# A change to a kernel

A Trainium2 kernel in raw Bass. Each change is traced through the code before it is run; then its result is given, and at the end why.

## The inputs

From the reference program:

~~~python
D_MODEL = 1024
BATCH = 1
SEQ = 1024
DEPTH = 1
HEAD_DIM = 64
MIX_WIDTH = D_MODEL
A_WIDTH = MIX_WIDTH // 2
A_Q_HEADS = A_WIDTH // HEAD_DIM
A_KV_HEADS = A_Q_HEADS // 4
A_GROUP = A_Q_HEADS // A_KV_HEADS
A_KV_WIDTH = A_KV_HEADS * HEAD_DIM
WINDOW = 128
BLOCK = 128
SPAN = BLOCK + 2 * WINDOW
B_WIDTH = MIX_WIDTH - A_WIDTH
B_HEADS = B_WIDTH // (2 * HEAD_DIM)
B_VDIM = 2 * HEAD_DIM
ROPE_THETA = 10000.0
EPS = 1e-6
SCALE = 1.0 / math.sqrt(HEAD_DIM)
NEG = -1e30
IN_SIZES = (A_WIDTH, A_KV_WIDTH, A_KV_WIDTH, A_WIDTH, B_WIDTH, B_WIDTH, B_WIDTH, B_WIDTH)
IN_WIDTH = sum(IN_SIZES)
IN_SPLITS = tuple(int(v) for v in np.cumsum(IN_SIZES)[:-1])
kernel_name = "hymba_swa_sink_diffattn_adaln_encoder"
_drawn_inputs = setup_inputs
def setup_inputs(seed: int = 0) -> dict:
    key = jax.random.key(seed)
    ks = jax.random.split(key, 20)
    f32 = jnp.float32
    nrm = lambda k, shape, s: jax.random.normal(k, shape, f32) * s
    L = DEPTH
    return {
        "x": nrm(ks[0], (BATCH, SEQ, D_MODEL), 1.0),
        "c": nrm(ks[1], (BATCH, D_MODEL), 1.0),
        "positions": (jnp.arange(SEQ, dtype=jnp.int32)[None, :]
                      + jax.random.randint(ks[2], (BATCH, 1), 0, 4096, dtype=jnp.int32)),
        "w_ada": nrm(ks[3], (L, D_MODEL, 3 * D_MODEL), D_MODEL ** -0.5),
        "b_ada": nrm(ks[4], (L, 3 * D_MODEL), 0.02),
        "norm_gain": 1.0 + nrm(ks[5], (L, D_MODEL), 0.05),
        "w_in": nrm(ks[6], (L, D_MODEL, IN_WIDTH), D_MODEL ** -0.5),
        "q_norm_a": 1.0 + nrm(ks[7], (L, HEAD_DIM), 0.05),
        "k_norm_a": 1.0 + nrm(ks[8], (L, HEAD_DIM), 0.05),
        "sink_a": nrm(ks[9], (L, A_Q_HEADS), 0.5),
        "q_norm_b": 1.0 + nrm(ks[10], (L, HEAD_DIM), 0.05),
        "k_norm_b": 1.0 + nrm(ks[11], (L, HEAD_DIM), 0.05),
        "lambda_q1": nrm(ks[12], (L, HEAD_DIM), 0.1),
        "lambda_k1": nrm(ks[13], (L, HEAD_DIM), 0.1),
        "lambda_q2": nrm(ks[14], (L, HEAD_DIM), 0.1),
        "lambda_k2": nrm(ks[15], (L, HEAD_DIM), 0.1),
        "subln_gain": 1.0 + nrm(ks[16], (L, B_VDIM), 0.05),
        "w_out": nrm(ks[17], (L, MIX_WIDTH, D_MODEL), MIX_WIDTH ** -0.5),
    }
def setup_inputs(seed=0):
    import zlib
    import numpy as np
    out = dict(_drawn_inputs(seed))
    spreads = {}
    factors = {'b_ada': 3.169,
     'norm_gain': 3.053,
     'q_norm_a': 8.0,
     'k_norm_a': 8.0,
     'sink_a': 8.0,
     'q_norm_b': 8.0,
     'k_norm_b': 8.0,
     'lambda_q1': 8.0,
     'lambda_k1': 6.333,
     'lambda_q2': 64.0,
     'lambda_k2': 8.0,
     'subln_gain': 3.91}
    for name, (base, spread) in spreads.items():
        noise = np.random.default_rng([zlib.crc32(name.encode()), seed]).standard_normal(out[name].shape)
        drawn = base * np.exp(spread * noise) if base else spread * noise
        out[name] = __import__('jax').numpy.asarray(drawn.astype(out[name].dtype))
    for name, factor in factors.items():
        out[name] = (out[name] * factor).astype(out[name].dtype)
    return out
~~~

## The kernel

This version passes the check below. Parts that the changes do not touch are left out, as marked.

~~~python
import numpy as np
from contextlib import ExitStack
import concourse.bass as bass
from concourse import mybir
F32 = mybir.dt.float32
F32R = mybir.dt.float32r
I32 = mybir.dt.int32
ACT = mybir.ActivationFunctionType
ALU = mybir.AluOpType
AXX = mybir.AxisListType.X
P = 128
S = 1024
D = 1024
HD = 64
NT = S // P
NK = D // P
CW = 512
HB = 4
HA = 8
GA = 2
NFULL = 6
NPROJ = (NFULL + 1) * NT
EPS = 1e-6
LAMBDA_INIT = 0.2
ROPE_THETA = 10000.0
MAGIC = 1.5 * 2.0 ** 23
PI_IN = 3.1415925
MASKED = -2.0 ** 100
def columns(parts):
    at, out = 0, {}
    for name, n in parts:
        out[name] = (at, at + n)
        at += n
    return out, at
PARAMS, N_PARAMS = columns((("gain", 4 * HD), ("gain_swapped", 4 * HD), ("sink", HA), ("subln", 2 * HD),
                            ("lambdas", 4 * HD), ("c", NK), ("b_shift", NK), ("b_scale", NK),
                            ("norm_gain", NK)))
CONSTS, N_CONSTS = columns((("identity", P), ("halves", HD), ("ones", P), ("band", 3 * P), ("inv_freq", HD // 2),
                            ("gain_scale", 4 * HD), ("swap_scale", 4 * HD)))
def two_pi_parts():
    rest, parts = 2 * np.pi, []
    for _ in range(3):
        step = 2.0 ** (np.floor(np.log2(rest)) - 8)
        parts.append(float(np.floor(rest / step) * step))
        rest -= parts[-1]
    return parts + [float(np.float32(rest))]
def hymba_kernel(nc, x, w_ada, w_in, w_kv, w_out, params, positions, b_gate, consts, out, debug=None):
    gates_dram = nc.dram_tensor("gates_dram", [S, D], F32, kind="Internal").ap()
    mem = ExitStack()
    def sb(name, shape, dt=F32):
        return mem.enter_context(nc.sbuf_tensor(name, shape, dt))
    def sem(name):
        return mem.enter_context(nc.semaphore(name))
    def phase_tensors(makers):
        with ExitStack() as scope:
            return [scope.enter_context(nc.sbuf_tensor(n, s, d)) for n, s, d in makers]
    with mem:
        cst = sb("cst", [P, N_CONSTS])
        par = sb("par", [P, N_PARAMS])
        ident_r = sb("ident_r", [P, P], F32R)
        gate_row = sb("gate_row", [P, D])
        small = sb("small", [P, 128])
        kv_a = sb("kv_a", [P, NT, 4 * HD])
        q_a = sb("q_a", [P, NT, HA * HD])
        def const(name):
            return cst[:, CONSTS[name][0]:CONSTS[name][1]]
        def param(name):
            return par[:, PARAMS[name][0]:PARAMS[name][1]]
        first = [("qk_b", [P, 2, NT, CW], F32), ("v_b", [P, NT, CW], F32)]
        (qk_b, v_b, h_hi, h_lo, w_hi, w_lo, w_raw, sq, rot, cos_sin, tab, stat) = phase_tensors(first + [
            ("h_hi", [P, NK, S], F32R), ("h_lo", [P, NK, S], F32R),
            ("w_hi", [P, NK, CW], F32R), ("w_lo", [P, NK, CW], F32R),
            ("w_raw", [P, 4, CW], F32), ("sq", [P, 2, CW], F32), ("rot", [P, 2, CW], F32),
            ("cos_sin", [P, 2, NT, HD // 2], F32), ("tab", [P, 2, NT, HD], F32),
            ("stat", [P, 4, NT, HA], F32)])
        hold, mod_acc = phase_tensors([("hold_qkv", [P, 3, NT, CW], F32), ("mod_acc", [P, 2 * D], F32)])
        (_, y_b, o_tb, prob, q1t, q2t, kt, q_st, k_st, v_hi, v_lo, at_hi, at_lo, bst) = phase_tensors([
            ("hold_qkv2", [P, 3, NT, CW], F32),
            ("y_b", [P, NT, CW], F32), ("o_tb", [P, 2, 2 * P], F32), ("prob", [P, 2, 2, S], F32),
            ("q1t", [P, 2, S], F32R), ("q2t", [P, 2, S], F32R), ("kt", [P, 2, S], F32R),
            ("q_st", [P, NT, 2, 3, HD], F32R), ("k_st", [P, NT, 2, 2, HD], F32R),
            ("v_hi", [P, NT, P], F32R), ("v_lo", [P, NT, P], F32R),
            ("at_hi", [P, NT, 2, 2 * P], F32R), ("at_lo", [P, NT, 2, 2 * P], F32R),
            ("bst", [P, 8, NT], F32)])
        lower = [("wo_hi", [P, NK, D], F32R), ("ka_st", [P, NT, GA, 2, HD], F32R), ("wo_raw", [P, 2, D], F32),
                 ("hold_yb", [P, NT, CW], F32), ("wo_lo", [P, NK, D], F32R)]
        (wo_hi, ka_st, wo_raw, _, wo_lo, prob_a, o_ta, qa_st, va_st, mask, kta, qa1, qa2, pt_hi, pt_lo,
         ast) = phase_tensors(lower + [
            ("prob_a", [P, 4, 3 * P], F32), ("o_ta", [P, GA, 4 * P], F32),
            ("qa_st", [P, HA, 3, HD], F32R), ("va_st", [P, 3, GA, 2, HD], F32R), ("mask", [P, 3 * P], F32R),
            ("kta", [P, GA, S], F32R), ("qa1", [P, 2, HA, P], F32R), ("qa2", [P, 2, HA, P], F32R),
            ("pt_hi", [P, GA, 3, 4 * P], F32R), ("pt_lo", [P, GA, 3, 4 * P], F32R),
            ("ast", [P, 2, 8, HA], F32)])
        (_, _, _, _, _, x_res, gates, y_cat, y_sq, yt_hi, yt_lo, o_out, cst3) = phase_tensors(
            [(n + "_", s, d) for n, s, d in lower] + [
            ("x_res", [P, 3, D], F32), ("gates", [P, 3, D], F32), ("y_cat", [P, 2, D], F32),
            ("y_sq", [P, CW], F32), ("yt_hi", [P, 2, NK, P], F32R), ("yt_lo", [P, 2, NK, P], F32R),
            ("o_out", [P, 2, D], F32), ("cst3", [P, 4, NT, HB], F32)])
        ps = [mem.enter_context(nc.psum_tensor(f"ps{i}", [P, 2, 512], F32)) for i in range(4)]
        acc = [ps[i // 2][:, i % 2, :] for i in range(4)]
        silu_c, scale_a, shift_b = small[:, 0:8], small[:, 8:16], small[:, 16:24]
        x_ssq, x_ms, x_std, x_rstd = (small[:, 24 + 8 * i:32 + 8 * i] for i in range(4))
        ones, neg_lam = small[:, 56:57], small[:, 57:58]
        lam_sum, lam_exp = small[:, 58:60], small[:, 60:62]
        pos_f = small[:, 72:80]
        neg_sink = small[:, 88:96]
        pos_i = small[:, 64:72].bitcast(I32)
        ada = qk_b[:, :, :, :].rearrange("p a t c -> p (a t c)").rearrange("p (s n) -> p s n", s=4)
        x_t = [v_b[:, :, :].rearrange("p t c -> p (t c)").rearrange("p (k s) -> p k s", k=NK // 2),
               q_a[:, :, :].rearrange("p t c -> p (t c)").rearrange("p (k s) -> p k s", k=NK // 2)]
        x_in = kv_a[:, :, :].rearrange("p t c -> p (t c)").rearrange("p (s n) -> p s n", s=2)
        gate_in = v_b[:, :, :].rearrange("p t c -> p (t c)").rearrange("p (s n) -> p s n", s=4)
        ang = sq[:, :, :].rearrange("p a c -> p (a c)")[:, 0:NT * HD // 2]
        ang_n, ang_r = (rot[:, i, 0:NT * HD // 2] for i in range(2))
        ang_c = sq[:, 1, 0:NT * HD // 2]
        load = sem("load")
        ada_in = [sem(f"ada_in{i}") for i in range(4)]
        ada_sum = sem("ada_sum")
        x_loaded = [sem(f"x_loaded{i}") for i in range(2)]
        x_squared, x_mean, x_root = sem("x_squared"), sem("x_mean"), sem("x_root")
        x_recip, x_normed, x_turned, x_kept = sem("x_recip"), sem("x_normed"), sem("x_turned"), sem("x_kept")
        setup_dve, setup_act, trig_step = sem("setup_dve"), sem("setup_act"), sem("trig_step")
# ... lines 123 to 142 left out
        a_qst, a_vst, a_qset, a_qt_act, a_qt_dve = (sem("a_qst"), sem("a_vst"), sem("a_qset"),
                                                    sem("a_qt_act"), sem("a_qt_dve"))
        a_qk, a_max, a_neg, a_exp, a_turn, a_hi, a_lo = (sem("a_qk"), sem("a_max"), sem("a_neg"), sem("a_exp"),
                                                         sem("a_turn"), sem("a_hi"), sem("a_lo"))
        a_pv, a_ot, a_back, a_y = sem("a_pv"), sem("a_ot"), sem("a_back"), sem("a_y")
        a_mask = sem("a_mask")
        a_sink, a_sink_exp, a_den = sem("a_sink"), sem("a_sink_exp"), sem("a_den")
# ... lines 150 to 159 left out
        ROPE0 = 2
        BANK0 = 1
        Y0 = 1
        def heads(ap, n):
            return ap.rearrange("p (h d) -> p h d", h=n)
        def wait_apart(name, engine, semaphore, value):
            engine.wait_ge(semaphore, value)
            if not isinstance(value, int):
                engine.sem_inc(carrier[name], 1)
        STEP0 = 6
        def steps(engine, step, after_exponentials):
            for s in range(STEP0):
                step(0, s, True)
            with engine.Fori(0, HB - 1) as h:
                for s in range(STEP0, STEP0 + NT):
                    step(h, s, True)
            for s in range(STEP0, STEP0 + NT):
                step(HB - 1, s, s < NT)
                if s == NT:
                    after_exponentials()
        def tile_steps(engine, step):
            def both(i0):
                for parity in range(2):
                    for s in range(4):
                        step(i0 + parity, parity, s)
            both(0)
            with engine.Fori(1, NT // 2 - 1) as half:
                both(half * 2)
            both(NT - 2)
            for s in range(4):
                step(NT, 0, s)
            step(NT + 1, 1, 0)
        def exists(i):
            return not isinstance(i, int) or 0 <= i < NT
        def n_keys(i):
            return 2 if isinstance(i, int) and i in (0, NT - 1) else 3
        def pair_before(i, s):
            return (i, s - 1) if s else (i - 1, 3)
        def head_q(h):
            return qk_b[:, 0, :, bass.ds(h * P, P)].rearrange("p t (c d) -> p t c d", c=2)
        def head_k(h):
            return qk_b[:, 1, :, bass.ds(h * P, P)].rearrange("p t (c d) -> p t c d", c=2)
        block = mem.enter_context(nc.Block())
        @block.sync
        def _(sp):
            sp.dma_start(par[:, :], params).then_inc(load, 16)
            sp.dma_start(cst[:, :], consts).then_inc(load, 16)
            sp.dma_start(pos_i, positions).then_inc(load, 16)
            for k in range(NK):
                if k >= 4:
                    sp.wait_ge(ada_sum, k - 3)
                sp.dma_start(ada[:, k % 4, :], w_ada[k * P:(k + 1) * P, 0:2 * D]).then_inc(ada_in[k % 4], 16)
                if k >= 2:
                    sp.wait_ge(x_turned, k - 1)
                sp.dma_start(x_in[:, k % 2, :], x[k * P:(k + 1) * P, :]).then_inc(x_loaded[k % 2], 16)
                if k < 4:
                    sp.dma_start(w_raw[:, k, :], w_in[k, :, :]).then_inc(w_loaded[k], 16)
            with sp.Fori(0, NFULL - 1) as ci:
                for k in range(4, 4 + NK):
                    sp.wait_ge(w_ready, ci * NK + k - 3)
                    sp.dma_start(w_raw[:, k % 4:k % 4 + 1, :],
                                 w_in[bass.ds(ci * NK + k, 1), :, :].rearrange("o p n -> p o n")
                                 ).then_inc(w_loaded[k % 4], 16)
# ... lines 223 to 229 left out
            for k in range(NK):
                if k >= 2:
                    sp.wait_ge(wo_split, 2 * (k - 1))
                sp.dma_start(wo_raw[:, k % 2, :], w_out[k * P:(k + 1) * P, :]).then_inc(wo_in[k % 2], 16)
            sp.wait_ge(a_y, NT)
            sp.dma_start(o_out[:, 0, :], b_gate.broadcast_to([P, D])).then_inc(bg_in, 16)
# ... lines 236 to 246 left out
        def _(pool):
# ... lines 248 to 261 left out
            def tables(g, m0):
                wait_apart("pool", pool, rope_done, ROPE0 + m0)
                gain = heads(param("gain"), 4)[:, bass.ds(g, 1), :].rearrange("p o (e d) -> p o e d", e=2)
                swap = heads(param("gain_swapped"), 4)[:, bass.ds(g, 1), :].rearrange("p o (e d) -> p o e d", e=2)
                for i, w in enumerate((gain, swap)):
                    for e in range(2):
                        dst = tab[:, i, :, :].rearrange("p t (e d) -> p t e d", e=2)[:, :, e, :]
                        pool.tensor_tensor(dst, cos_sin[:, i, :, :],
                                           w[:, :, e, :].broadcast_to([P, NT, HD // 2]),
                                           ALU.mult).then_inc(table_done, 1)
            def norm_chunk(ci, g, place, n_heads):
                tables(g, g * NT)
                wait_apart("pool", pool, table_done, 4 * g + 4)
                for t in range(NT):
                    wait_apart("pool", pool, bank_free[t % 4], 2 * ci + t // 4 + 1 + BANK0)
                    rope(place(t), n_heads, t, g * NT + t)
# ... lines 278 to 288 left out
            for k in range(NK):
                if k >= 4:
                    pool.wait_ge(gate_sum, k - 3)
                pool.dma_start(gate_in[:, k % 4, :], w_ada[k * P:(k + 1) * P, 2 * D:3 * D]
                               ).then_inc(gate_loaded[k % 4], 16)
            norm_chunk(5, 2, lambda t: q_a[:, t, :], HA)
            norm_chunk(6, 3, lambda t: kv_a[:, t, 0:2 * HD], GA)
            wait_apart("pool", pool, rope_done, ROPE0 + 4 * NT)
            for b in range(4):
# ... lines 298 to 300 left out
            def hi(dst, src, done):
                one = ones
                while len(one.shape) < len(src.shape):
                    one = one.unsqueeze(1)
                pool.tensor_tensor(dst, src, one.broadcast_to(list(src.shape)), ALU.mult).then_inc(done, 1)
            def lo(dst, src, high, done):
                pool.tensor_tensor(dst, src, high.bitcast(F32), ALU.subtract).then_inc(done, 1)
            def stage_high(h, c):
                if c == 0:
                    wait_apart("pool", pool, b_set, 6 * h)
                hi(q_st[:, :, c, 0, :], head_q(h)[:, :, c, :], b_stage)
                hi(q_st[:, :, c, 2, :], head_q(h)[:, :, c, :], b_stage)
                hi(k_st[:, :, c, 0, :], head_k(h)[:, :, c, :], b_stage)
            def stage_low(h):
                wait_apart("pool", pool, b_stage, 10 * h - 4)
                for c in range(2):
                    lo(q_st[:, :, c, 1, :], head_q(h)[:, :, c, :], q_st[:, :, c, 0, :], b_stage)
                    lo(k_st[:, :, c, 1, :], head_k(h)[:, :, c, :], k_st[:, :, c, 0, :], b_stage)
            def stage_v(h, half):
                r = slice(4 * half, 4 * half + 4)
                v = v_b[:, r, bass.ds(h * P, P)]
                hi(v_hi[:, r, :], v, b_v)
                wait_apart("pool", pool, b_v, 4 * h + 2 * half + 1)
                lo(v_lo[:, r, :], v, v_hi[:, r, :], b_v)
            def combine(h, s):
                wait_apart("pool", pool, b_small, 2 * (NT * h + s) + 2)
                pool.tensor_tensor(prob[:, 0, 1, :], prob[:, 0, 1, :],
                                   bst[:, 6, s % NT:s % NT + 1].broadcast_to([P, S]), ALU.mult
                                   ).then_inc(b_scaled, 1)
                wait_apart("pool", pool, b_scaled, 4 * h + s // 2 + 1)
                pool.tensor_tensor(prob[:, 0, 0, :], prob[:, 0, 0, :], prob[:, 0, 1, :], ALU.add
                                   ).then_inc(b_attn[0], 1)
            def between(h, more):
                combine(h, 6)
                combine(h, 8)
# ... lines 336 to 339 left out
                stage_v(h + 1, 1)
                if more:
                    stage_high(h + 2, 0)
                combine(h, 12)
                if more:
                    stage_high(h + 2, 1)
                    stage_low(h + 2)
# ... lines 347 to 356 left out
            between(HB - 2, False)
            ka = kv_a[:, :, 0:2 * HD].rearrange("p t (g d) -> p t g d", g=GA)
            for g in range(GA):
                hi(ka_st[:, :, g, 0, :], ka[:, :, g, :], a_kst)
            pool.wait_ge(a_kst, 2)
            for g in range(GA):
                lo(ka_st[:, :, g, 1, :], ka[:, :, g, :], ka_st[:, :, g, 0, :], a_kst)
            combine(HB - 1, 6)
            def stage_qa(i):
                if i >= 1:
                    pool.wait_ge(a_qset, 4 * i)
                else:
                    pool.wait_ge(b_set, 6 * HB)
                q = heads(q_a[:, i, :], HA)
                hi(qa_st[:, :, 0, :], q, a_qst)
                hi(qa_st[:, :, 2, :], q, a_qst)
                pool.wait_ge(a_qst, 3 * i + 1)
                lo(qa_st[:, :, 1, :], q, qa_st[:, :, 0, :], a_qst)
            def stage_va(i, g):
                if i >= 1:
                    pool.wait_ge(a_pv, 2 * i - 1 + g)
                k0 = max(i - 1, 0)
                v = kv_a[:, k0:k0 + n_keys(i), 2 * HD + g * HD:2 * HD + (g + 1) * HD]
                hi(va_st[:, 0:n_keys(i), g, 0, :], v, a_vst)
                pool.wait_ge(a_vst, 4 * i + 2 * g + 1)
                lo(va_st[:, 0:n_keys(i), g, 1, :], v, va_st[:, 0:n_keys(i), g, 0, :], a_vst)
            def split_wo(k):
                pool.wait_ge(wo_in[k % 2], 16 * (k // 2 + 1))
                hi(wo_hi[:, k, :], wo_raw[:, k % 2, :], wo_split)
                pool.wait_ge(wo_split, 2 * k + 1)
                lo(wo_lo[:, k, :], wo_raw[:, k % 2, :], wo_hi[:, k, :], wo_split)
            stage_qa(0)
            pool.tensor_tensor(mask[:, :], const("band"), ones.broadcast_to([P, 3 * P]), ALU.mult).then_inc(a_mask, 1)
            stage_va(0, 0)
            stage_va(0, 1)
# ... lines 392 to 403 left out
            def squares(t):
                if t >= 1:
                    pool.wait_ge(c_ssq, 2 * t - 1)
                yb = y_b[:, t, :]
                pool.tensor_tensor(y_sq[:, :], yb, yb, ALU.mult).then_inc(c_sq, 1)
# ... lines 409 to 422 left out
            def residual(t):
                s = t % 2
                pool.wait_ge(c_scaled, t + 1)
                pool.tensor_tensor(o_out[:, s, :], o_out[:, s, :], x_res[:, t % 3, :], ALU.add).then_inc(c_out, 1)
# ... lines 427 to 438 left out
        def _(act):
# ... lines 440 to 444 left out
            def split_w(k):
                act.wait_ge(w_loaded[k % 4], 16 * (k // 4 + 1))
                act.activation(w_hi[:, k, :], w_raw[:, k % 4, :], ACT.Copy).then_inc(w_hi_done, 1)
            act.wait_ge(setup_act, 3)
            for k in range(NK):
# ... lines 450 to 459 left out
                for half in range(2):
                    act.activation(x_t[half][:, :, k * P:(k + 1) * P], ps[2 + k % 2][:, half, :].rearrange(
                        "p (k s) -> p k s", k=4), ACT.Copy).then_inc(x_kept, 1)
            for k in range(4, NK):
                split_w(k)
# ... lines 465 to 471 left out
            def refill(ci, n):
                for k in range(NK):
                    if k < NK - 1:
                        act.wait_ge(w_slot_free, (NK - 1) * ci + k + 1)
                    else:
                        act.wait_ge(proj_done, NT * ci + NT)
                    act.wait_ge(w_loaded[k % 4], 32 * ci + 16 * (k // 4) + 48)
                    act.activation(w_hi[:, k, 0:n], w_raw[:, k % 4, 0:n], ACT.Copy).then_inc(w_hi_done, 1)
            def norm_tile(ci, t, m, n):
                act.wait_ge(proj_done, NT * ci + t + 1)
                act.wait_ge(rope_done, m + t + 1)
                act.activation(sq[:, t % 2, 0:n], acc[t % 4][:, 0:n], ACT.Square).then_inc(squared, 1)
                act.wait_ge(ssq_done, 2 * (m + t) + 2)
                act.activation(stat[:, 2, t, 0:n // HD], stat[:, 1, t, 0:n // HD], ACT.Sqrt).then_inc(std_done, 1)
            def copy_tile(ci, t):
                act.wait_ge(proj_done, NT * ci + t + 1)
                act.activation(v_b[:, t, :], acc[t % 4], ACT.Copy).then_inc(bank_free[t % 4], 1)
            def gate_tile(ci, t):
                act.wait_ge(proj_done, NT * ci + t + 1)
                act.wait_ge(gate_stored[t % 2], (ci - 3) * (16 * NT // 2) + 16 * (t // 2) + 16)
                act.activation(sq[:, t % 2, :], acc[t % 4], ACT.Silu).then_inc(bank_free[t % 4], 1)
                act.wait_ge(bank_free[t % 4], 2 * ci + t // 4 + 1 + BANK0)
                act.dma_start(gates_dram[t * P:(t + 1) * P, bass.ds((ci - 3) * CW, CW)], sq[:, t % 2, :]
                              ).then_inc(gate_stored[t % 2], 16)
# ... lines 496 to 522 left out
            for place, src in ((0, 0), (2, 0)):
                act.activation(q_st[:, :, :, place, :], head_q(0), ACT.Copy).then_inc(b_first_hi, 1)
                if place == 0:
                    act.activation(k_st[:, :, :, 0, :], head_k(0), ACT.Copy).then_inc(b_first_hi, 1)
            def set_copy(h, n):
                act.wait_ge(b_set, 6 * h + n + 1)
                act.activation((q1t, q2t, kt)[n % 3][:, n // 3, :],
                               ps[n % 2][:, :, :].rearrange("p a c -> p (a c)"), ACT.Copy).then_inc(b_set_act, 1)
            for n in (0, 2, 4):
                set_copy(0, n)
            def o_copy(h, s, new):
                if s % 2 == 1 and s >= 5 and (new or s < NT + 5):
                    m = (s - 5) // 2
                    act.wait_ge(b_pv, 4 * h + m + 1)
                    act.activation(o_tb[:, m % 2, :], ps[3][:, 0, (m % 2) * 2 * P:(m % 2 + 1) * 2 * P], ACT.Copy
                                   ).then_inc(b_ot, 1)
            def step(h, s, new):
                g = NT * h + s
                if s >= 2 and (new or s < NT + 2):
                    act.wait_ge(b_turn, g - 1)
                    act.activation(at_hi[:, :, (s - 2) // 2 % 2, (s % 2) * P:(s % 2 + 1) * P],
                                   ps[2][:, :, :].rearrange("p a (k s) -> p (a k) s", k=4), ACT.Copy
                                   ).then_inc(b_hi, 1)
                if not new:
                    o_copy(h, s, new)
                    return
                for c in range(2):
                    act.wait_ge(b_max, 2 * g + c + 1)
                    act.activation(prob[:, s % 2, c, :], ps[c][:, :, :].rearrange("p a c -> p (a c)"), ACT.Exp,
                                   bias=bst[:, c, s % NT:s % NT + 1],
                                   accum_out=bst[:, 2 + c, s % NT:s % NT + 1]).then_inc(b_exp, 1)
                if s == NT - 1 and not (isinstance(h, int) and h == HB - 1):
                    for n in (0, 2, 4):
                        set_copy(h + 1, n)
                o_copy(h, s, new)
            def keys_a():
                act.wait_ge(a_kset, 1)
                act.activation(kta[:, 0, :], ps[0][:, :, :].rearrange("p a c -> p (a c)"), ACT.Copy
                               ).then_inc(a_kt_act, 1)
            steps(act, step, keys_a)
            def q_copy(i, parity, half):
                act.wait_ge(a_qset, 4 * i + 2 * half + 1)
                act.activation(qa1[:, parity, 4 * half:4 * half + 4, :].rearrange("p h s -> p (h s)"),
                               ps[3][:, 1, :], ACT.Copy).then_inc(a_qt_act, 1)
            def step_a(i, parity, s):
                n = 4 * i + s
                bi, bs = pair_before(i, s)
                if exists(bi):
                    nk = n_keys(bi)
                    act.wait_ge(a_turn, n)
                    act.activation(pt_hi[:, bs // 2, 0:nk, (bs % 2) * 2 * P:(bs % 2 + 1) * 2 * P].rearrange(
                        "p k (h s) -> p h k s", h=2), ps[2][:, :, 0:nk * P].rearrange("p h (k s) -> p h k s", k=nk),
                        ACT.Copy).then_inc(a_hi, 1)
                if exists(i):
                    nk = n_keys(i)
                    act.wait_ge(a_neg, n + 1)
                    for hh in range(2):
                        act.activation(prob_a[:, 2 * (s % 2) + hh, 0:nk * P], ps[s % 2][:, hh, 0:nk * P], ACT.Exp,
                                       bias=ast[:, parity, 1, 2 * s + hh:2 * s + hh + 1],
                                       accum_out=ast[:, parity, 2, 2 * s + hh:2 * s + hh + 1]).then_inc(a_exp, 1)
                if s % 2 == 0 and exists(i - 1):
                    act.wait_ge(a_pv, 2 * i - 1 + s // 2)
                    act.activation(o_ta[:, s // 2, :], ps[3][:, 0, :], ACT.Copy).then_inc(a_ot, 1)
                if s % 2 == 0 and exists(i) and exists(i + 1):
                    q_copy(i + 1, 1 - parity, s // 2)
                if s == 3 and exists(i):
                    act.wait_ge(a_sink, i + 1)
                    act.activation(ast[:, parity, 4, :], ast[:, parity, 3, :], ACT.Exp).then_inc(a_sink_exp, 1)
            q_copy(0, 0, 0)
            q_copy(0, 0, 1)
            tile_steps(act, step_a)
            def root(t):
                act.wait_ge(c_ssq, 2 * t + 2)
                act.activation(cst3[:, 2, t, :], cst3[:, 1, t, :], ACT.Sqrt).then_inc(c_std, 1)
            def y_hi(t):
                act.wait_ge(c_turn, t + 1)
                act.activation(yt_hi[:, t % 2, :, :].rearrange("p k s -> p (k s)"),
                               ps[2][:, :, :].rearrange("p a c -> p (a c)"), ACT.Copy).then_inc(c_hi, 1)
            for t in range(NT):
                root(t)
                y_hi(t)
        @block.vector
        def _(dve):
            dve.memset(ones, 1.0).then_inc(setup_dve, 1)
            dve.wait_ge(load, 48)
            dve.tensor_tensor(param("gain"), param("gain"), const("gain_scale"), ALU.mult).then_inc(setup_dve, 1)
            dve.tensor_tensor(param("gain_swapped"), param("gain_swapped"), const("swap_scale"), ALU.mult
                              ).then_inc(setup_dve, 1)
            n_trig = [0]
            def link(instruction):
                n_trig[0] += 1
                instruction.then_inc(trig_step, 1)
                dve.wait_ge(trig_step, n_trig[0])
            link(dve.tensor_copy(ident_r[:, :], const("identity")))
            link(dve.tensor_copy(pos_f, pos_i))
            link(dve.tensor_tensor(ang.rearrange("p (t d) -> p t d", t=NT),
                                   pos_f.unsqueeze(2).broadcast_to([P, NT, HD // 2]),
                                   const("inv_freq").unsqueeze(1).broadcast_to([P, NT, HD // 2]), ALU.mult))
            for place, turn in ((ang_r, 0.0), (ang_c, 0.25)):
                link(dve.tensor_scalar(ang_n, ang, 1.0 / (2 * np.pi), turn, ALU.mult, ALU.add))
# ... lines 623 to 630 left out
            def low_w(k):
                dve.wait_ge(w_hi_done, k + 1)
                dve.tensor_tensor(w_lo[:, k, :], w_raw[:, k % 4, :], w_hi[:, k, :].bitcast(F32), ALU.subtract
                                  ).then_inc(w_ready, 1)
# ... lines 635 to 672 left out
            def refill(ci, n):
                for k in range(NK):
                    dve.wait_ge(w_hi_done, NK * ci + k + NK + 1)
                    dve.tensor_tensor(w_lo[:, k, 0:n], w_raw[:, k % 4, 0:n], w_hi[:, k, 0:n].bitcast(F32),
                                      ALU.subtract).then_inc(w_ready, 1)
# ... lines 678 to 693 left out
            def norm_chunk(ci, m, place, n, next_n):
                for t in range(NT - 1):
                    norm_tile(ci, t, m, place(t), n)
                if next_n:
                    refill(ci, next_n)
                norm_tile(ci, NT - 1, m, place(NT - 1), n)
# ... lines 700 to 728 left out
            def set_copy(h, n):
                dve.wait_ge(b_set, 6 * h + n + 1)
                dve.tensor_copy((q1t, q2t, kt)[n % 3][:, n // 3, :],
                                ps[n % 2][:, :, :].rearrange("p a c -> p (a c)")).then_inc(b_set_dve, 1)
            for n in (1, 3, 5):
                set_copy(0, n)
            def write_y(h, s):
                if s % 2 == 1 and s >= 7:
                    m = (s - 7) // 2
                    dve.wait_ge(b_back, 4 * h + m + 1)
                    dve.tensor_tensor(y_b[:, 2 * (m % 4):2 * (m % 4) + 2, bass.ds((h + m // 4) * P, P)],
                                      ps[3][:, 1, (m % 2) * 2 * P:(m % 2 + 1) * 2 * P].rearrange(
                                          "p (t d) -> p t d", t=2),
                                      bst[:, 4, 2 * (m % 4):2 * (m % 4) + 2].unsqueeze(2).broadcast_to([P, 2, P]),
                                      ALU.mult).then_inc(b_y, 1)
            def step(h, s, new):
                g = NT * h + s
                j = s % NT
                if new:
                    for c in range(2):
                        dve.wait_ge(b_qk, 2 * g + c + 1)
                        dve.tensor_reduce(bst[:, c, j:j + 1], ps[c][:, :, :].rearrange("p a c -> p (a c)"), AXX,
                                          ALU.max, negate=True).then_inc(b_max, 1)
                if s >= 2 and (new or s < NT + 2):
                    dve.wait_ge(b_hi, g - 1)
                    place = slice((s % 2) * P, (s % 2 + 1) * P)
                    dve.tensor_tensor(at_lo[:, :, (s - 2) // 2 % 2, place],
                                      ps[2][:, :, :].rearrange("p a (k s) -> p (a k) s", k=4),
                                      at_hi[:, :, (s - 2) // 2 % 2, place].bitcast(F32), ALU.subtract
                                      ).then_inc(b_lo, 1)
                write_y(h, s)
                if not new:
                    return
                if s == NT - 1 and not (isinstance(h, int) and h == HB - 1):
                    for n in (1, 3, 5):
                        set_copy(h + 1, n)
                dve.wait_ge(b_exp, 2 * g + 2)
                dve.reciprocal(bst[:, 4:6, j:j + 1], bst[:, 2:4, j:j + 1]).then_inc(b_small, 1)
                dve.wait_ge(b_small, 2 * g + 1)
                dve.scalar_tensor_tensor(bst[:, 6, j:j + 1], bst[:, 2, j:j + 1], bst[:, 5, j:j + 1], neg_lam,
                                         ALU.mult, ALU.mult).then_inc(b_small, 1)
                if s % 2 == 1:
                    dve.wait_ge(b_small, 2 * g + 2)
                    dve.scalar_tensor_tensor(prob[:, 1, 0, :], prob[:, 1, 1, :], bst[:, 6, j:j + 1],
                                             prob[:, 1, 0, :], ALU.mult, ALU.add).then_inc(b_attn[1], 1)
            def keys_a():
                dve.wait_ge(a_kset, 2)
                dve.tensor_copy(kta[:, 1, :], ps[1][:, :, :].rearrange("p a c -> p (a c)")).then_inc(a_kt_dve, 1)
            steps(dve, step, keys_a)
            def q_copy(i, parity, half):
                dve.wait_ge(a_qset, 4 * i + 2 * half + 2)
                dve.tensor_copy(qa2[:, parity, 4 * half:4 * half + 4, :].rearrange("p h s -> p (h s)"),
                                ps[3][:, 1, :]).then_inc(a_qt_dve, 1)
            def step_a(i, parity, s):
                n = 4 * i + s
                bi, bs = pair_before(i, s)
                if exists(i):
                    nk = n_keys(i)
                    pair = slice(2 * s, 2 * s + 2)
                    dve.wait_ge(a_qk, n + 1)
                    dve.tensor_reduce(ast[:, parity, 0, pair], ps[s % 2][:, :, 0:nk * P], AXX, ALU.max, negate=True
                                      ).then_inc(a_max, 1)
                    dve.wait_ge(a_max, n + 1)
                    dve.tensor_tensor(ast[:, parity, 1, pair], ast[:, parity, 0, pair], neg_sink[:, pair], ALU.min
                                      ).then_inc(a_neg, 1)
                if s == 3 and exists(i):
                    dve.wait_ge(a_neg, n + 1)
                    dve.tensor_tensor(ast[:, parity, 3, :], ast[:, parity, 1, :], param("sink"), ALU.add
                                      ).then_inc(a_sink, 1)
                if s == 0 and exists(i - 2):
                    dve.wait_ge(a_back, i - 1)
                    dve.wait_ge(a_den, 2 * i - 2)
                    dve.tensor_tensor(heads(q_a[:, bass.ds(i - 2, 1), :].rearrange("p o c -> p (o c)"), HA),
                                      heads(ps[3][:, 1, :], HA),
                                      ast[:, parity, 6, :].unsqueeze(2).broadcast_to([P, HA, HD]), ALU.mult
                                      ).then_inc(a_y, 1)
                if exists(bi):
                    nk = n_keys(bi)
                    place = pt_hi[:, bs // 2, 0:nk, (bs % 2) * 2 * P:(bs % 2 + 1) * 2 * P]
                    low = pt_lo[:, bs // 2, 0:nk, (bs % 2) * 2 * P:(bs % 2 + 1) * 2 * P]
                    dve.wait_ge(a_hi, n)
                    dve.tensor_tensor(low.rearrange("p k (h s) -> p h k s", h=2),
                                      ps[2][:, :, 0:nk * P].rearrange("p h (k s) -> p h k s", k=nk),
                                      place.rearrange("p k (h s) -> p h k s", h=2).bitcast(F32), ALU.subtract
                                      ).then_inc(a_lo, 1)
                if s == 0 and exists(i - 1):
                    dve.wait_ge(a_sink_exp, i)
                    dve.tensor_tensor(ast[:, 1 - parity, 5, :], ast[:, 1 - parity, 4, :], ast[:, 1 - parity, 2, :],
                                      ALU.add).then_inc(a_den, 1)
                    dve.wait_ge(a_den, 2 * i - 1)
                    dve.reciprocal(ast[:, 1 - parity, 6, :], ast[:, 1 - parity, 5, :]).then_inc(a_den, 1)
                if s in (1, 2) and exists(i) and exists(i + 1):
                    q_copy(i + 1, 1 - parity, s - 1)
            q_copy(0, 0, 0)
            q_copy(0, 0, 1)
            tile_steps(dve, step_a)
            dve.wait_ge(gate_mm, 1)
            dve.wait_ge(bg_in, 16)
            dve.wait_ge(a_den, 2 * NT)
            dve.tensor_tensor(gate_row[:, :], ps[1][:, :, :].rearrange("p a c -> p (a c)"),
                              o_out[:, 0, :], ALU.add).then_inc(gate_done, 1)
            def statistics(t):
                dve.wait_ge(c_sq, t + 1)
                dve.tensor_reduce(cst3[:, 0, t, :], heads(y_sq[:, :], HB), AXX, ALU.add).then_inc(c_ssq, 1)
                dve.wait_ge(c_ssq, 2 * t + 1)
                dve.tensor_scalar(cst3[:, 1, t, :], cst3[:, 0, t, :], 1.0 / (2 * HD), EPS, ALU.mult, ALU.add
                                  ).then_inc(c_ssq, 1)
                dve.wait_ge(c_std, t + 1)
                dve.reciprocal(cst3[:, 3, t, :], cst3[:, 2, t, :]).then_inc(c_rstd, 1)
                dve.wait_ge(c_rstd, t + 1)
                dve.tensor_tensor(heads(y_b[:, t, :], HB), heads(y_b[:, t, :], HB),
                                  cst3[:, 3, t, :].unsqueeze(2).broadcast_to([P, HB, 2 * HD]), ALU.mult
                                  ).then_inc(c_norm, 1)
            def y_low(t):
                dve.wait_ge(c_hi, t + 1)
                dve.tensor_tensor(yt_lo[:, t % 2, :, :].rearrange("p k s -> p (k s)"),
                                  ps[2][:, :, :].rearrange("p a c -> p (a c)"),
                                  yt_hi[:, t % 2, :, :].rearrange("p k s -> p (k s)").bitcast(F32), ALU.subtract
                                  ).then_inc(c_lo, 1)
            def scaled(t):
                dve.wait_ge(c_mm, t + 1)
                if t >= 2:
                    dve.wait_ge(stored[t % 2], 16 * (t // 2))
                dve.tensor_tensor(o_out[:, t % 2, :], ps[t % 2][:, :, :].rearrange("p a c -> p (a c)"),
                                  gate_row[:, :], ALU.mult).then_inc(c_scaled, 1)
# ... lines 854 to 862 left out
        def _(pe):
            ident = const("identity")
            pe.wait_ge(load, 48)
            pe.wait_ge(setup_dve, 4)
# ... lines 867 to 931 left out
            def turn(h, j):
                pe.wait_ge(b_attn[j % 2], 4 * h + j // 2 + 1)
                if not (isinstance(h, int) and h == 0 and j == 0):
                    pe.wait_ge(b_lo, NT * h + j)
                for k in range(NT):
                    last = pe.transpose(ps[2][:, k // 4, (k % 4) * P:(k % 4 + 1) * P],
                                        prob[:, j % 2, 0, k * P:(k + 1) * P], ident)
                last.then_inc(b_turn, 1)
# ... lines 940 to 954 left out
            def back(h, m):
                pe.wait_ge(b_ot, 4 * h + m + 1)
                pe.wait_ge(b_y, 4 * h + m + Y0)
                for t in range(2):
                    last = pe.transpose(ps[3][:, 1, (2 * (m % 2) + t) * P:(2 * (m % 2) + t + 1) * P],
                                        o_tb[:, m % 2, t * P:(t + 1) * P], ident)
                last.then_inc(b_back, 1)
            def step(h, s, new):
                change = s == NT - 1
                more = new and not (isinstance(h, int) and h == HB - 1 and change)
                head, j = (h + 1, s + 1 - NT) if s + 1 >= NT else (h, s + 1)
                if more and not change:
                    scores(head, j, 0)
                if more and change:
                    sets(head, (0, 1))
                if s >= 1 and (new or s < NT + 1):
                    turn(h, s - 1)
                if more and change:
                    sets(head, (2, 3, 4, 5))
                    scores(head, 0, 0)
                    scores(head, 0, 1)
                if more and not change:
                    scores(head, j, 1)
                if s >= 6 and s % 2 == 0:
                    back(h, (s - 6) // 2)
                if s >= 3 and (new or s < NT + 3):
                    pv(h, (s - 3) // 2, (s - 3) % 2)
# ... lines 982 to 984 left out
            def keys_a():
                pe.wait_ge(a_kst, 4)
                pe.wait_ge(b_exp, 2 * NT * HB)
                for g in range(GA):
                    for t in range(NT):
                        last = pe.transpose(ps[g][:, t // 4, (t % 4) * P:(t % 4 + 1) * P].bitcast(F32R),
                                            ka_st[:, t, g, :, :].rearrange("p a d -> p (a d)"), ident_r[:, :])
                    last.then_inc(a_kset, 1)
            steps(pe, step, keys_a)
            def q_unit(i, u):
                if u == 0:
                    pe.wait_ge(a_qst, 3 * i + 3)
                    if isinstance(i, int) and i == 0:
                        pe.wait_ge(b_y, 4 * HB + Y0)
                    elif isinstance(i, int) and i < 3:
                        pe.wait_ge(a_qt_dve, 2 * i)
                    else:
                        pe.wait_ge(a_y, i - 2)
                elif u % 2 == 1:
                    pe.wait_ge(a_qt_act, 2 * i + u // 2 + 1)
                else:
                    pe.wait_ge(a_qt_dve, 2 * i + u // 2)
                for hh in range(4):
                    last = pe.transpose(ps[3][:, 1, hh * P:(hh + 1) * P].bitcast(F32R),
                                        qa_st[:, 4 * (u // 2) + hh, u % 2:u % 2 + 2, :].rearrange("p a d -> p (a d)"),
                                        ident_r[:, :])
                last.then_inc(a_qset, 1)
            def scores_a(i, parity, s):
                if s % 2 == 0:
                    pe.wait_ge(a_qt_act, 2 * i + s // 2 + 1)
                    pe.wait_ge(a_qt_dve, 2 * i + s // 2 + 1)
                if not (isinstance(i, int) and i == 0 and s < 2):
                    pe.wait_ge(a_exp, 2 * (4 * i + s) - 2)
                nk = n_keys(i)
                first = isinstance(i, int) and i == 0
                for hh in range(2):
                    o = ps[s % 2][:, hh, 0:nk * P]
                    keys = kta[:, s // 2, bass.ds(0 if first else (i - 1) * P, nk * P)]
                    pe.matmul(o, qa1[:, parity, 2 * s + hh, :], keys, start=True, stop=False)
                    pe.matmul(o, qa2[:, parity, 2 * s + hh, :], keys, start=False, stop=False)
                    last = pe.matmul(o, ident_r[:, :], mask[:, P if first else 0:(P if first else 0) + nk * P],
                                     start=False, stop=True)
                last.then_inc(a_qk, 1)
            def turn_a(i, s):
                n = 4 * i + s
                pe.wait_ge(a_exp, 2 * n + 2)
                if not (isinstance(i, int) and n == 0):
                    pe.wait_ge(a_lo, n)
                for hh in range(2):
                    for k in range(n_keys(i)):
                        last = pe.transpose(ps[2][:, hh, k * P:(k + 1) * P],
                                            prob_a[:, 2 * (s % 2) + hh, k * P:(k + 1) * P], ident)
                last.then_inc(a_turn, 1)
            def pv_a(i, g):
                pe.wait_ge(a_lo, 4 * i + 2 * g + 2)
                pe.wait_ge(a_vst, 4 * i + 2 * g + 2)
                if not (isinstance(i, int) and i == 0 and g == 0):
                    pe.wait_ge(a_ot, 2 * i + g)
                nk = n_keys(i)
                for k in range(nk):
                    v = va_st[:, k, g, :, :].rearrange("p a d -> p (a d)")
                    pe.matmul(ps[3][:, 0, :], v, pt_hi[:, g, k, :], start=(k == 0), stop=False)
                    last = pe.matmul(ps[3][:, 0, :], v, pt_lo[:, g, k, :], start=False, stop=(k == nk - 1))
                last.then_inc(a_pv, 1)
            def back_a(i):
                pe.wait_ge(a_ot, 2 * i + 2)
                if exists(i + 2):
                    pe.wait_ge(a_qt_dve, 2 * i + 6)
                else:
                    pe.wait_ge(a_y, i)
                for n in range(2 * 4):
                    last = pe.matmul(ps[3][:, 1, n * HD:(n + 1) * HD],
                                     o_ta[:, n // 4, (n % 4) * P:(n % 4 + 1) * P], const("halves"),
                                     start=True, stop=True)
                last.then_inc(a_back, 1)
            def step_a(i, parity, s):
                bi, bs = pair_before(i, s)
                more = exists(i) and exists(i + 1)
                if exists(bi):
                    turn_a(bi, bs)
                if s == 2 and more:
                    q_unit(i + 1, 2)
                if s < 3 and exists(i):
                    scores_a(i, parity, s + 1)
                elif s == 3 and more:
                    scores_a(i + 1, 1 - parity, 0)
                if s == 3 and exists(i):
                    pv_a(i, 0)
                if s == 1 and exists(i - 1):
                    pv_a(i - 1, 1)
                if s == 3 and exists(i - 1):
                    back_a(i - 1)
                if s < 3 and more:
                    q_unit(i + 1, (0, 1, 3)[s])
            for u in range(4):
                q_unit(0, u)
            pe.wait_ge(a_kt_act, 1)
            pe.wait_ge(a_kt_dve, 1)
            pe.wait_ge(a_mask, 1)
            scores_a(0, 0, 0)
            tile_steps(pe, step_a)
            for half in range(2):
                last = pe.matmul(ps[1][:, half, :], const("ones"), gate_row[:, half * 512:(half + 1) * 512],
                                 start=True, stop=True)
            last.then_inc(gate_mm, 1)
            def turn_y(t):
                pe.wait_ge(c_cat, 2 * t + 2)
                if t >= 1:
                    pe.wait_ge(c_lo, t)
                for k in range(NK):
                    last = pe.transpose(ps[2][:, k // 4, (k % 4) * P:(k % 4 + 1) * P],
                                        y_cat[:, t % 2, k * P:(k + 1) * P], ident)
                last.then_inc(c_turn, 1)
            pe.wait_ge(wo_split, 2 * NK)
            pe.wait_ge(a_y, NT)
            turn_y(0)
            for t in range(NT):
                pe.wait_ge(c_lo, t + 1)
                if t >= 2:
                    pe.wait_ge(c_scaled, t - 1)
                elif t == 1:
                    pe.wait_ge(gate_done, 1)
                for half in range(2):
                    o = ps[t % 2][:, half, :]
                    w = slice(half * 512, (half + 1) * 512)
                    for k in range(NK):
                        pe.matmul(o, yt_hi[:, t % 2, k, :], wo_hi[:, k, w], start=(k == 0), stop=False)
                        pe.matmul(o, yt_hi[:, t % 2, k, :], wo_lo[:, k, w], start=False, stop=False)
                        last = pe.matmul(o, yt_lo[:, t % 2, k, :], wo_hi[:, k, w], start=False, stop=(k == NK - 1))
                    if half == 0 and t + 1 < NT:
                        turn_y(t + 1)
                last.then_inc(c_mm, 1)
    return nc
def constants():
    c = np.zeros((P, N_CONSTS), np.float32)
    def put(name, value):
        c[:, CONSTS[name][0]:CONSTS[name][1]] = value
    put("identity", np.eye(P))
    put("halves", np.concatenate([np.eye(HD)] * 2))
    put("ones", 1.0)
    q, k = np.arange(P)[:, None], np.arange(P)[None, :]
# ... lines 1126 to 1132 left out
    sign = np.tile(np.repeat(np.float32([-1.0, 1.0]), HD // 2), 4)
    put("swap_scale", scale * sign)
    return c
def kernel(x, c, positions, w_ada, b_ada, norm_gain, w_in, q_norm_a, k_norm_a, sink_a, q_norm_b, k_norm_b,
# ... lines 1137 to 1139 left out
    def a(v):
        return np.ascontiguousarray(np.asarray(v))
# ... lines 1142 to 1144 left out
    def rows(v):
        return np.broadcast_to(v.reshape(1, -1), (P, v.size))
    def cols(v):
        return v.reshape(NK, P).T
# ... lines 1149 to 1161 left out
    args = [nc.dram_tensor(f"in_{n}", v.shape, mybir.dt.from_np(v.dtype), kind="ExternalInput").ap()
            for n, v in arrays.items()]
    out = nc.dram_tensor("out", (S, D), F32, kind="ExternalOutput").ap()
# ... lines 1165 to 1168 left out
~~~

## The check

Each version is built for the chip and then run in the instruction-level simulator with its race detector on. The run must end, and the outputs must be finite and agree with the reference within bounds. A version can fail by a data race, a semaphore race, a deadlock, NaN or inf, wrong values, a read of memory that it has not written, or a refusal by the build. The simulator fills memory that was never written with NaN and refuses most reads of bytes that still belong to an earlier tile.

## Change 1, to the kernel above

~~~diff
--- before.py
+++ after.py
@@ -188,7 +188,8 @@
             both(NT - 2)
             for s in range(4):
                 step(NT, 0, s)
-            step(NT + 1, 1, 0)
+            for s in range(2):
+                step(NT + 1, 1, s)
         def exists(i):
             return not isinstance(i, int) or 0 <= i < NT
         def n_keys(i):
@@ -583,8 +584,8 @@
                 if s % 2 == 0 and exists(i - 1):
                     act.wait_ge(a_pv, 2 * i - 1 + s // 2)
                     act.activation(o_ta[:, s // 2, :], ps[3][:, 0, :], ACT.Copy).then_inc(a_ot, 1)
-                if s % 2 == 0 and exists(i) and exists(i + 1):
-                    q_copy(i + 1, 1 - parity, s // 2)
+                if s in (1, 2) and exists(i) and exists(i + 1):
+                    q_copy(i + 1, 1 - parity, s - 1)
                 if s == 3 and exists(i):
                     act.wait_ge(a_sink, i + 1)
                     act.activation(ast[:, parity, 4, :], ast[:, parity, 3, :], ACT.Exp).then_inc(a_sink_exp, 1)
@@ -795,7 +796,7 @@
                     dve.wait_ge(a_neg, n + 1)
                     dve.tensor_tensor(ast[:, parity, 3, :], ast[:, parity, 1, :], param("sink"), ALU.add
                                       ).then_inc(a_sink, 1)
-                if s == 0 and exists(i - 2):
+                if s == 1 and exists(i - 2):
                     dve.wait_ge(a_back, i - 1)
                     dve.wait_ge(a_den, 2 * i - 2)
                     dve.tensor_tensor(heads(q_a[:, bass.ds(i - 2, 1), :].rearrange("p o c -> p (o c)"), HA),
@@ -817,8 +818,8 @@
                                       ALU.add).then_inc(a_den, 1)
                     dve.wait_ge(a_den, 2 * i - 1)
                     dve.reciprocal(ast[:, 1 - parity, 6, :], ast[:, 1 - parity, 5, :]).then_inc(a_den, 1)
-                if s in (1, 2) and exists(i) and exists(i + 1):
-                    q_copy(i + 1, 1 - parity, s - 1)
+                if s in (2, 3) and exists(i) and exists(i + 1):
+                    q_copy(i + 1, 1 - parity, s - 2)
             q_copy(0, 0, 0)
             q_copy(0, 0, 1)
             tile_steps(dve, step_a)
@@ -1063,7 +1064,7 @@
                 if exists(bi):
                     turn_a(bi, bs)
                 if s == 2 and more:
-                    q_unit(i + 1, 2)
+                    q_unit(i + 1, 1)
                 if s < 3 and exists(i):
                     scores_a(i, parity, s + 1)
                 elif s == 3 and more:
@@ -1072,10 +1073,10 @@
                     pv_a(i, 0)
                 if s == 1 and exists(i - 1):
                     pv_a(i - 1, 1)
-                if s == 3 and exists(i - 1):
-                    back_a(i - 1)
-                if s < 3 and more:
-                    q_unit(i + 1, (0, 1, 3)[s])
+                if s == 0 and exists(i - 2):
+                    back_a(i - 2)
+                if s > 0 and more:
+                    q_unit(i + 1, (0, 0, 2, 3)[s])
             for u in range(4):
                 q_unit(0, u)
             pe.wait_ge(a_kt_act, 1)
~~~

### Trace

1. The diff, hunk by hunk.
 - `tile_steps`: the tail becomes `step(NT + 1, 1, 0)` and `step(NT + 1, 1, 1)` on PE, ACT and DVE.
 - ACT `q_copy` moves from s 0, 2 to s 1, 2. It reads `ps[3][:, 1]`, writes `qa1`, waits on `a_qset` and increments `a_qt_act`.
 - DVE write of y (`q_a` from `ps[3][:, 1]`, with `ast[..., 6, :]`; `a_back`, `a_den`, `a_y`) moves from s 0 to s 1.
 - DVE `q_copy` moves from s 1, 2 to s 2, 3 (`qa2`, `a_qt_dve`).
 - PE: the early unit at s = 2 becomes unit 1 instead of 2. The late units become 0, 2, 3 at s = 1, 2, 3.
 - PE: `back_a(i - 1)` at s = 3 becomes `back_a(i - 2)` at s = 0. It reads `o_ta`, writes `ps[3][:, 1]`, waits on `a_ot` and increments `a_back`.

2. PE order in step i after the change:
 - s0: `turn_a(i-1,3)`, `scores_a(i,1)`, `back_a(i-2)`.
 - s1: `turn_a(i,0)`, `scores_a(i,2)`, `pv_a(i-1,1)`, unit 0 of tile i+1.
 - s2: `turn_a(i,1)`, unit 1, `scores_a(i,3)`, unit 2.
 - s3: `turn_a(i,2)`, `scores_a(i+1,0)`, `pv_a(i,0)`, unit 3.

 Units keep the order 0, 1, 2, 3, so the `a_qset` counts still name the right unit.

3. Tail: are the trips right? The loop covers half = 1, 2, so i = 2..5, and `both(6)` gives 6, 7. At i = 8, s 0, PE runs `back_a(6)`, and DVE writes y(6) at s 1. At i = 9, s 0, PE runs `back_a(7)`; DVE at s 1 writes y(7), parity 1, which is tile 7's parity. In the added step, `exists(9)` and `exists(8)` are false, so no pv, exp or turn is added. The final `a_y` is 8, as `pe.wait_ge(a_y, NT)` needs. Closed.

4. Can the q units and copies deadlock? Take i = 3, tile 4.
 - Unit 0 (s1) waits `a_y` >= 2. y(1) is written at DVE i = 3, s 1, after `a_back` >= 2 from `back_a(1)` at PE s 0. DVE reaches it after the reduce of `scores_a(3,1)`, which was issued at PE s 0.
 - ACT's half 0 at s 1 waits `a_qset` 17, which is unit 0. Unit 1 at PE s 2 waits `a_qt_act` 9, supplied by that copy.
 - DVE's half 0 at s 2 waits 18, which is unit 1. Unit 2 waits `a_qt_dve` 9, supplied by it.
 - ACT's half 1 at s 2 waits 19, unit 2. Unit 3 at s 3 waits `a_qt_act` 10. DVE's half 1 at s 3 waits 20.
 - `scores_a(4,0)` at s 3 needs 9 and 9, both met. `scores_a(4,2)` at i = 4, s 1 needs 10 and 10, met at i = 3.

 For tiles 1 and 2, unit 0 waits `a_qt_dve` 2 and 4, already supplied. No cycle appears among PE, ACT and DVE. The Pool order of `stage_qa` and `stage_va` is partly left out, so it is not judged.

5. Is `ps[3][:, 1]` kept in order? `back_a(i-2)` waits `a_qt_dve` >= 2(i-2)+6 = 2i+2, meaning both DVE copies of tile i. Unit 3 of tile i had already waited for ACT's second copy. For `back_a(6)` and `back_a(7)` the wait is `a_y` 6 and 7, given by y(5) and y(6). Unit 0 of tile i+1 waits `a_y` i-1, which is y(i-2). The bank is closed by those waits.

6. `ast` at DVE: y(i-2) reads `ast[:, parity, 6]` at step i, s 1. Its slot is rewritten only by the reciprocal for tile i at step i+1, s 0, behind DVE's own wait `a_den` >= 2i+1, raised by the add just before it, which DVE issues after y(i-2). The wait `a_den` 2i-2 is met at step i-1. Closed.

7. `qa1` and `qa2`: tile i+1 overwrites tile i-1's parity. The last reader, `scores_a(i-1,3)`, is PE step i-1, s 2. The copies wait on `a_qset` from later PE work, and the Trainium skill states that matmuls start and complete in program order. Closed.

8. `o_ta` has shape `[P, GA, 4 * P]`: one slot for each g, with no tile parity. Does the later `back_a` still read it before the next overwrite? The writer is ACT:
 `act.wait_ge(a_pv, 2 * i - 1 + s // 2)` then `act.activation(o_ta[:, s // 2, :], ps[3][:, 0, :], ACT.Copy)`, at s 0 and 2, for tile i-1. The reader is PE `back_a`, which reads `o_ta[:, n // 4, ...]` for both g.

9. The old order, with i = 2: `back_a(1)` ran at PE step 2, s 3, after `pv_a(2,0)`. ACT's overwrite of `o_ta[:, 0]` by tile 2 came at step 3, s 0, behind that step's `act.wait_ge(a_turn, n)` with n = 12. The twelfth turn, `turn_a(2,3)`, was issued at PE step 3, s 0, after `back_a(1)`. PE completes in order, so that wait protected the read, although `a_pv` alone did not.

10. The new order, i = 2, s 0. PE issues `turn_a(1,3)` (`a_turn` becomes 8), `scores_a(2,1)`, then `back_a(0)`, which must read tile 0's `o_ta`. ACT at the same step waits as follows:
 - pt_hi: `a_turn` >= 8, given by `turn_a(1,3)`, issued before `back_a(0)`.
 - exp: `a_neg` >= 9, from DVE's reduce of `scores_a(2,0)`, a PE instruction of step 1, s 3.
 - copy: `a_pv` >= 3, from `pv_a(1,0)`, also step 1, s 3.

 ACT then writes tile 1 into `o_ta[:, 0, :]`. None of these increments comes from `back_a(0)` or from a later PE instruction.

11. Could something hold `back_a(0)` ahead of the write, or the write behind it, by another route? `back_a(0)` waits `a_ot` >= 2, met by tile 0's two copies; `a_ot` 3 from the overwrite satisfies it too. It also waits `a_qt_dve` >= 6, supplied by DVE at step 1, s 3. ACT has no wait on `a_back` or `a_y` before the copy. Its wait on `a_qset` (unit 0 of tile 3, behind `a_y`) comes only at s 1, after the write. DVE's `a_neg` 9 precedes y(0) at s 1, so it carries nothing either. Read and write of `o_ta[:, 0, :]` are unordered.

12. `o_ta[:, 1]`: ACT writes it at s 2, after `a_pv` >= 4 from `pv_a(1,1)`, PE step 2, s 1, later than `back_a(0)`. That half is ordered; only g = 0 is exposed. The same happens at every step i = 2..8: at i = 8, s 0, ACT waits `a_turn` 32 and `a_pv` 15, both from PE work before `back_a(6)`. `back_a(7)` has no later overwrite.

13. Weighing: the `o_ta[:, 0]` pair has no ordering on any schedule, first at i = 2. If ACT wins, heads 0 to 3 of tile 0 also take tile 1's values, but the missing order itself is the earlier fault. The hand-overs on the PSUM bank, the q buffers and the tail hold. The forecast is a data race between ACT's copy into `o_ta[:, 0, :]` and the transposing matmuls of `back_a(i - 2)`.

Verdict before the run: it fails with a data race (chance of passing: 4 in 100).

### Result

The version failed with a data race.

~~~text
RaceCondition: Single-core race (core 0)
WRITE(o_ta) without proper synchronization with prior op READ(o_ta) which is PE instruction #2723, but this WRITE is only synchronized with PE instructions through #2716.
Prior Instruction I-5072 :  PE Matmult wait:S[a_qt_dve]>=R[PE_tmp_5069] out=[dt.float32@ps3_set+512:[[1024, 128], [1, 64]]] in=[dt.float32@cst_set+128:[[1248, 128], [1, 64]], dt.float32@o_ta_set:[[1024, 128], [1, 128]]] start_tensor_calc=True stop_tensor_calc=True tile_size=(128, 128) tile_position=(0, 0) 
Current Instruction I-1939 : ACT Activation wait:S[a_pv]>=R[Activation_tmp_1936] out=[dt.float32@o_ta_set:[[1024, 128], [1, 512]]] in=[dt.float32@ps3_set:[[1024, 128], [1, 512]], 0, 1, 0] func=ActivationFunctionType.Copy  update:S[a_ot]++1
~~~

## Trying a fix

Steps 8 to 11 found it. The READ is `back_a(i - 2)` on PE (#2723, waiting on `a_qt_dve`); the WRITE is ACT's 512-column copy into `o_ta[:, 0]`, whose `a_pv` wait leaves it ordered only through PE #2716. ACT needs `a_back` >= i - 1 before that copy.

~~~diff
--- before.py
+++ after.py
@@ -584,4 +584,6 @@
                 if s % 2 == 0 and exists(i - 1):
                     act.wait_ge(a_pv, 2 * i - 1 + s // 2)
+                    if s == 0 and exists(i - 2):
+                        act.wait_ge(a_back, i - 1)
                     act.activation(o_ta[:, s // 2, :], ps[3][:, 0, :], ACT.Copy).then_inc(a_ot, 1)
                 if s in (1, 2) and exists(i) and exists(i + 1):
~~~

`back_a(i - 2)` is the increment of `a_back` to i - 1, so the wait orders its reads before the overwrite; the g = 1 copy follows through `a_pv` 2i. The new risk is a cycle, but `back_a(i - 2)` needs only `a_ot` 2i - 2 and `a_qt_dve` 2i + 2 from step i - 1, or `a_y` 6 from y(5) in step 7. The tail and the left-out Pool and SP lines have not been run this far, which leaves some doubt. Chance of passing: 88 in 100.

The patched version passed the check.

The run confirms that with the `a_back` wait the schedule ends cleanly in the simulator; the patched version was not run on a chip. The patch cures the fault and gives up the overlap of `back_a(i - 2)` with ACT's g = 0 copy.

"whose `a_pv` wait leaves it ordered only through PE #2716" names the wrong wait: `a_turn` >= 8 reaches further along PE than `a_pv` >= 3. "needs only" omits PE's earlier waits in that step, `a_lo` 4i - 1 and `a_exp` 8i.

## Why change 1 failed

The rule is the code's waits plus the message: a single-slot buffer that another engine reads may be rewritten only after a wait that covers its last read. Before the change, ACT's next `act.wait_ge(a_turn, n)` covered a PE instruction issued after `back_a(i - 1)`.

The Trainium skill's architecture overview calls unsynchronised concurrent access a real hazard, so a chip could mix two tiles' values; not run.

The trace in hindsight. The forecast was right. Steps 8 to 11 decided it: step 8 found the single slot, step 9 the wait that had protected it, and step 10 the three waits that all end before `back_a(0)`. Step 12 rightly confined it to g = 0.

Step 4 left the Pool order open, partly on left-out lines. The patched version keeps the change's schedule and passed, so the Pool order, the longer tail and the `ps[3][:, 1]` order hold in the simulator. No second fault was named.

To carry over. When a reader is moved later past another engine's overwrite of a single-slot buffer, list every wait the writer makes before its write and check that the count of one of them cannot be reached before the moved read is done. A compute instruction at or after that read on the reader's engine may raise it, where that engine completes in order, or another engine may raise it after a wait of its own that covers the read.
